# A change to a kernel

A Trainium2 kernel in raw Bass. Each change is traced through the code before it is run; then its result is given, and at the end why.

## The inputs

From the reference program:

~~~python
D_MODEL = 1024
BATCH = 1
SEQ = 512
DEPTH = 2
NORM_EPS = 1e-6
ROPE_BASE = 10000.0
RW_HEADS = 4
RW_HEAD_DIM = 64
RW_DIM = RW_HEADS * RW_HEAD_DIM
RW_DECAY_RANK = 32
RW_A_RANK = 32
RW_V_RANK = 32
RW_GATE_RANK = 64
RW_GN_EPS = 64e-5
RW_IN = 3 * RW_DIM + RW_DECAY_RANK + RW_A_RANK + RW_GATE_RANK
RET_HEADS = 4
RET_HEAD_DIM = 64
RET_DIM = RET_HEADS * RET_HEAD_DIM
RET_CHUNK = 128
RET_IN = 4 * RET_DIM
MLA_HEADS = 8
MLA_NOPE = 64
MLA_ROPE = 32
MLA_V = 64
MLA_Q_RANK = 384
MLA_KV_RANK = 256
MLA_DIM = MLA_HEADS * MLA_V
MLA_IN = MLA_Q_RANK + MLA_KV_RANK + MLA_ROPE
ATTN_BLOCK = 128
IN_DIM = RW_IN + RET_IN + MLA_IN
MIX_DIM = RW_DIM + RET_DIM + MLA_DIM
D_FF = -(-(8 * D_MODEL) // (3 * 256)) * 256
N_EVEN = (DEPTH + 1) // 2
N_ODD = DEPTH // 2
RG_WIDTH = D_MODEL
RG_HEADS = 8
RG_HEAD_DIM = RG_WIDTH // RG_HEADS
RG_CONV = 4
RG_C = 8.0
RG_CONV_LEFT = 2
SC_WIDTH = D_MODEL
SC_CONV = 3
SC_CONV_LEFT = 1
EVEN_IN = 2 * RG_WIDTH + 4 * SC_WIDTH
GLA_HEADS = 4
def setup_inputs(seed=0):
    out = dict(first_inputs(seed))
    for name, value in second_inputs(seed + 1).items():
        if name != "x":
            out[name + "_2"] = value
    return out
def setup_inputs(seed=0):
    import zlib
    import numpy as np
    out = dict(_drawn_inputs(seed))
    spreads = {}
    factors = {'rw_gn_b': 3.125,
     'rw_v0': 28.192,
     'mla_q_norm': 3.71,
     'rg_gate_b_2': 8.0,
     'rw_v1': 6.404,
     'rw_v2': 6.641}
    for name, (base, spread) in spreads.items():
        noise = np.random.default_rng([zlib.crc32(name.encode()), seed]).standard_normal(out[name].shape)
        drawn = base * np.exp(spread * noise) if base else spread * noise
        out[name] = jnp.asarray(drawn.astype(out[name].dtype))
    for name, factor in factors.items():
        out[name] = (out[name] * factor).astype(out[name].dtype)
    return out
~~~

## The kernel

This version passes the check below. Parts that the changes do not touch are left out, as marked.

~~~python
from collections import deque
from contextlib import ExitStack
import numpy as np
import concourse.bass as bass
from concourse import mybir
ALU = mybir.AluOpType
ACT = mybir.ActivationFunctionType
F32 = mybir.dt.float32
F32R = mybir.dt.float32r
I32 = mybir.dt.int32
AX_X = mybir.AxisListType.X
P = 128
D = 1024
T = 512
NT = T // P
DT = D // P
# ... lines 17 to 23 left out
RW_CHUNK = 64
# ... lines 25 to 36 left out
GLA_CHUNK = 64
# ... lines 38 to 79 left out
def constants():
# ... lines 81 to 92 left out
    at, to = (i % RW_CHUNK)[:, None], np.arange(RW_CHUNK)[None, :]
# ... lines 94 to 125 left out
        for half in range(2):
# ... lines 127 to 134 left out
        for half in range(2):
# ... lines 136 to 150 left out
        for half in range(2):
# ... lines 152 to 155 left out
        for half in range(2):
# ... lines 157 to 179 left out
        for half in range(2):
# ... lines 181 to 213 left out
        for half in range(2):
# ... lines 215 to 262 left out
        self.sem, self.value = None, 0
    def up(self, sem):
        self.given[id(sem)] = self.given.get(id(sem), 0) + 1
        self.sem, self.value = sem, self.given[id(sem)]
        return sem
    def next(self, sem, n=1):
        self.seen[id(sem)] = self.seen.get(id(sem), 0) + n
        return self.seen[id(sem)]
def two_blocks(nc, x_in, pos_in, slabs_in, par_in, small_in, gates_in, con_in, gain_in, out):
    with ExitStack() as ctx:
# ... lines 273 to 301 left out
        epsilon = sb("epsilon", [P, 5])
# ... lines 303 to 307 left out
        def A(t, n=1):
            return arena[:, t:t + n, :]
        FIRST_HALF = slice(0, DT * P)
        SECOND_HALF = slice(DT * P, 2 * DT * P)
        def R(t):
            return arena_split[:, t, :]
        def flat(t, n):
            return arena[:, t:t + n, :].rearrange("p a b -> p (a b)")
        def cst(name):
            o, n = CON[name]
            return con[:, o:o + n]
        def pr(name, m=0):
            o, _ = PAR[name]
            return par[:, o + m:o + m + 1]
# ... lines 322 to 330 left out
        high_ready, parts_ready = sem("high_ready"), sem("parts_ready")
        slab_loaded = [sem(f"slab_loaded{i}") for i in range(SLOTS)]
        psum_ready, act_released, dve_released = sem("psum_ready"), sem("act_released"), sem("dve_released")
        act_done, dve_done, pool_done = sem("act_done"), sem("dve_done"), sem("pool_done")
        released = {"act": act_released, "dve": dve_released}
        square_ready = sem("square_ready")
        residual_square_ready = sem("residual_square_ready")
        odd_squares_summed = sem("odd_squares_summed")
        square_used = sem("square_used")
        squares_summed = sem("squares_summed")
# ... lines 341 to 348 left out
        residual_ready = sem("residual_ready")
# ... lines 350 to 403 left out
        slab_index = {name: n for n, (name, _) in enumerate(plan)}
        split_slabs = [name for name, _ in plan]
        split_index = {name: n for n, name in enumerate(split_slabs)}
        HN_HIGH, HN_LOW = 31, 39
        FN_HIGH, FN_LOW = list(range(37, 45)), [10, 11, 12, 30, 31, 32, 47, 48]
        LAT_HIGH, LAT_LOW = [47, 48, 49, 50, 51], [25, 26, 27, 28, 52]
        HN_HIGHS, HN_LOWS = list(range(HN_HIGH, HN_HIGH + DT)), list(range(HN_LOW, HN_LOW + DT))
        MIX_ORDER = (4, 5, 6, 7, 2, 3, 0, 1)
        MIX_HIGH = {4: 33, 5: 34, 6: 35, 7: 36, 2: 45, 3: 46, 0: 25, 1: 26}
        EVEN_ORDER = (8, 9, 10, 11, 12, 13, 14, 0, 1, 2, 3, 4, 5, 6, 7, 15)
# ... lines 414 to 416 left out
        slab_group, slab_freed = {}, {}
        book = {}
# ... lines 419 to 461 left out
            return A((46, 28)[hd % 2])[:, 0, :]
        def gla_mix(m):
            return m // 2 + 4 * (m % 2)
        def token_h(j, n):
            if j < 2:
                return trig[:, 2 * j + n, :]
            o = CON["decay"][0] + (2 * (j - 2) + n) * T
# ... lines 469 to 480 stand in the diff
        def q_tile(hd):
            return (hd + MLA_H // 2) % MLA_H
        def probabilities(u):
            return A(47 + u % P_TILES)[:, 0, 0:(u % NT + 1) * P]
        def turned(l, hd):
            side = (ring_high_plain, ring_low_plain)[hd % 2]
            slot = (split_index[f"q_nope{l}"] + hd // 2) % SLOTS
            return side[:, slot, :].rearrange("p (j t) -> p j t", t=T)
        def finished(key):
            return book[key][0] + 1
        def bank(key):
            return banks[bank_of[key]]
# ... lines 493 to 495 left out
        def taken(key):
            _, who, count = book[key]
            return released[who], count
        block = ctx.enter_context(nc.Block())
        @block.tensor
        def _(pe):
            cnt = Count()
            def open_bank(key):
                n = rotation.popleft()
                if n in last_user:
                    _, who, count = book[last_user[n]]
                    pe.wait_ge(released[who], count)
                bank_of[key] = n
                return banks[n]
            def enter(key, owner):
                owned[owner].append(key)
                book[key] = (len(order), owner, len(owned[owner]))
                order.append(key)
                last_user[bank_of[key]] = key
                rotation.append(bank_of[key])
            def group(key, owner):
                b = open_bank(key)
                enter(key, owner)
                return b
# ... lines 520 to 533 left out
            def split_slab(name):
                slab_group[slab_index[name]] = len(order)
                n = split_index[name]
                pe.wait_ge(slab_split, n + 1)
                return ring_high[:, n % SLOTS, :], ring_low[:, n % SLOTS, :]
            def product(out, weight, right, start, stop):
                pe.matmul(out, weight[0], right[0], start=start, stop=False)
                pe.matmul(out, weight[0], right[1], start=False, stop=False)
                return pe.matmul(out, weight[1], right[0], start=False, stop=stop)
# ... lines 543 to 551 left out
            def split_tiles(pair_of_views, first, kt):
                high, low = pair_of_views
                return [(high[:, first + k * P:first + (k + 1) * P], low[:, first + k * P:first + (k + 1) * P])
                        for k in range(kt)]
# ... lines 556 to 562 left out
            hn_parts = parts(HN_HIGHS, HN_LOWS)
# ... lines 564 to 568 left out
            def pair(name, keys, owners, step=None, between=None, rights=None):
                for n, (key, owner) in enumerate(zip(keys, owners)):
                    split_gemm(key, owner, split_tiles(split_slab(name), n * DT * P, DT), rights or hn_parts,
                               step if n == 0 else None)
                    if n == 0 and between:
                        between()
            def parts_step(k):
                pe.wait_ge(parts_ready, cnt.next(parts_ready))
            def token_major(keys, names, width, between=None):
                held = [open_bank(key) for key in keys]
# ... lines 579 to 593 left out
            def norm_sum(tag):
                pe.wait_ge(ones_loaded, 16)
                pe.wait_ge(squares_summed, cnt.next(squares_summed))
                gemm(("ss", tag), "act", rows, [cst("ones")], [A(51)[:, 0, :]])
# ... lines 598 to 718 left out
            def rwkv(l, beside):
# ... lines 720 to 751 left out
                def turned_inverse(n, hp):
                    bk = group(("X", l, n, hp), "act")
# ... lines 754 to 769 left out
                def by_token(name, left, right, hp):
                    bk = group((name, l, hp), "act")
# ... lines 772 to 873 left out
                for c in range(1, NC - 1):
                    if c in (3, 5):
                        beside(2)
                    bk = group(("st", l, c), "dve")
# ... lines 878 to 911 left out
            for l in range(DEPTH):
# ... lines 913 to 939 left out
                mix = dict(zip(MIX_ORDER, parts([MIX_HIGH[k] for k in MIX_ORDER], MIX_ORDER)))
                def out_weights(m):
                    return split_tiles(split_slab(f"out{l}_{m // 2}"), (m % 2) * DT * P, DT)
                held = {}
                early = [(k, m) for k in MIX_ORDER[:-2] for m in range(2)]
                def out_product(k, m):
                    if m not in held:
                        held[m] = open_bank(("o", l, m)), out_weights(m)
                    bk, w = held[m]
# ... lines 949 to 974 left out
                for half in range(2):
                    for j in range(half * FH, (half + 1) * FH):
                        if j == 0:
                            both = split_slab(f"gu{l}_0")
                            split_gemm(("up", l, 0), "dve", split_tiles(both, DT * P, DT), fn_parts, parts_step)
                            norm_sum(("ffn", l))
                            split_gemm(("gate", l, 0), "act", split_tiles(both, 0, DT), fn_parts)
                            slab_group[slab_index[f"gu{l}_0"]] = len(order) - 1
                        else:
                            pair(f"gu{l}_{j}", [("gate", l, j), ("up", l, j)], ["act", "dve"], rights=fn_parts)
                    for m in range(DT):
                        split_gemm(("down", l, m, half), "dve", split_tiles(split_slab(f"down{l}_{m}_{half}"), 0, FH),
                                   parts(FF_HIGH, FF_LOW), parts_step if m == 0 else None)
            def norm_sum_both():
                pe.wait_ge(squares_summed, cnt.next(squares_summed))
                gemm(("ss", "even"), "act", rows, [cst("ones")], [A(10)[:, 0, :]])
                gemm(("ss", "final"), "act", rows, [cst("ones")], [A(51)[:, 0, :]])
# ... lines 992 to 1000 left out
            pair("even_xa_za0", [("xa", 0), ("za", 0)], ["dve", "act"], parts_step, norm_sum_both)
            for m in range(DT):
                if m:
                    rg_gates(m)
                pair(f"even_xb_gc{m}", [("xb", m), ("gc", m)], ["dve", "dve"])
                if m == 0:
                    rg_gates(0)
                if m < DT - 1:
# ... lines 1009 to 1042 stand in the diff
                pe.wait_ge(*taken(("gv", 0, NT - 1)))
                b = group("lr", "dve")
                for j in range(NT):
                    js = slice(j * P, (j + 1) * P)
                    mm = pe.transpose(b[:, js], A(GATE_TOKEN)[:, 0, js], cst("ident"))
                mm.then_inc(psum_ready, 1)
            def gla_gates(hd):
                pe.wait_ge(*taken("lr"))
                ways = [group(("gz", hd, d), "dve") for d in range(2)]
                o = GLR + hd * P
                for j in range(NT):
                    js = slice(j * P, (j + 1) * P)
                    for d, b in enumerate(ways):
                        r = slice(GATE_ROWS * d, GATE_ROWS * d + 1 + GATE_RANK)
                        mm = pe.matmul(b[:, js], A(24)[r, 0, js], small[r, o:o + P], start=(j == 0), stop=(j == NT - 1))
                mm.then_inc(psum_ready, 2)
            def gla_sums(hd):
                for d in range(2):
                    pe.wait_ge(*taken(("gz", hd, d)))
                ways = [group(("gc", hd, half), "act") for half in range(2)]
                for d in range(2):
                    for j in range(NT):
                        for half, b in enumerate(ways):
                            r = slice(GLA_CHUNK * half, GLA_CHUNK * (half + 1))
                            o = (d * NT + j) * GLA_CHUNK
                            mm = pe.matmul(b[:, o:o + GLA_CHUNK], gla_t(hd, d, 0)[r, j * P:(j + 1) * P],
                                           cst(("sum_forward", "sum_backward")[d])[r], start=(d == 0 and j == 0),
                                           stop=(d == 1 and j == NT - 1))
                mm.then_inc(psum_ready, 2)
            def values_of(n, between=None):
# ... lines 1073 to 1088 left out
                    mm = pe.matmul(b[:, :], cst("ones"), gla_square_tile(hd, eh), start=(eh == 0), stop=(eh == 1))
                mm.then_inc(psum_ready, 1)
            def gla_scores(hd):
                long, short = (group(("gs", hd, n), "dve") for n in range(2))
                early, late = slice(0, GLA_CHUNK), slice(GLA_CHUNK, P)
                for j in range(NT):
                    js = slice(j * P, (j + 1) * P)
                    ss = slice(j * GLA_CHUNK, (j + 1) * GLA_CHUNK)
# ... lines 1097 to 1173 left out
            mix = parts([16 + k for k in range(DT)], [gla_mix(k) for k in range(DT)])
            def token_mix(k, j):
                return [m[:, j * P:(j + 1) * P] for m in mix[k]]
            for n in range(2):
                w = []
                held = [group(("oo", j, n), "dve") for j in range(NT)]
# ... lines 1180 to 1203 left out
        def _(act):
            cnt = Count()
            f = act.activation
            def copy_out(key, dst, rows=slice(0, P), n=T, scale=1.0, func=ACT.Copy):
                act.wait_ge(psum_ready, finished(key))
                b = bank(key)
                f(dst, b[rows, 0:n], func, scale=scale).then_inc(cnt.up(act_released), 1)
            def inverse_root(key, to, n, eps=0):
                act.wait_ge(psum_ready, finished(key))
                b = bank(key)
                f(to, b[:, :], ACT.Ln, bias=epsilon[:, eps:eps + 1], scale=1.0 / n).then_inc(cnt.up(act_done), 1)
                act.wait_ge(cnt.sem, cnt.value)
                f(to, to, ACT.Exp, scale=-0.5).then_inc(cnt.up(act_released), 1)
# ... lines 1217 to 1225 left out
            def prepare(name, slabs=SLOTS):
                for n in range(len(splits), min(split_index[name] + slabs, len(split_slabs))):
                    slab, cols = plan[slab_index[split_slabs[n]]]
                    at = slab_index[slab]
                    act.wait_ge(slab_loaded[at % SLOTS], 16 * (at // SLOTS + 1))
                    if n >= SLOTS:
                        old = split_slabs[n - SLOTS]
                        act.wait_ge(*slab_freed.get(old, (psum_ready, slab_group[slab_index[old]] + 1)))
                    f(ring_high[:, n % SLOTS, 0:cols], ring[:, at % SLOTS, 0:cols],
                      ACT.Copy).then_inc(cnt.up(slab_high_ready), 1)
                    splits.append(slab)
# ... lines 1237 to 1248 left out
            for l in range(DEPTH):
# ... lines 1250 to 1261 left out
                if l == 0:
                    prepare(f"in{l}_k")
                    for n in range(2):
# ... lines 1265 to 1267 left out
                        f(trig[:, 2 * n + 1, :], trig[:, 2 * n, :], ACT.Sin,
                          scale=con[:, o + n:o + n + 1]).then_inc(cnt.up(act_done), 1)
# ... lines 1270 to 1290 left out
                for j in range(NT):
                    act.wait_ge(psum_ready, finished(("rv", l, j)))
                    b = bank(("rv", l, j))
                    f(A(KEY_TOKEN)[:, 0, j * P + 64:j * P + 96], b[:, RW_DIM:RV_WIDTH], ACT.Copy,
                      scale=rstd_token[:, j:j + 1]).then_inc(cnt.up(act_done), 1)
                    f(A(21 + j // 2)[:, 0, j % 2 * RW_DIM:(j % 2 + 1) * RW_DIM], b[:, 0:RW_DIM], ACT.Copy,
                      scale=rstd_token[:, j:j + 1]).then_inc(cnt.up(act_released), 1)
# ... lines 1298 to 1337 left out
                for u in range(MLA_H * NT + 4):
# ... lines 1339 to 1354 left out
                    if u < MLA_H * NT:
# ... lines 1356 to 1359 left out
                        f(probabilities(u), bank(("s", l, u))[:, 0:(u % NT + 1) * P], ACT.Exp, bias=stat[:, 1, u:u + 1],
                          scale=-1.0, accum_out=stat[:, 2, u:u + 1]).then_inc(cnt.up(act_released), 1)
# ... lines 1362 to 1446 left out
                act.wait_ge(square_used, cnt.next(square_used))
# ... lines 1448 to 1452 left out
                for half in range(2):
                    for j in range(half * FH, (half + 1) * FH):
                        prepare(f"gu{l}_{j}")
                        if l == 0 and j == 2:
                            act.wait_ge(lam_exp_ready, cnt.next(lam_exp_ready))
                            f(sp_t[:, 0, :], sp_t[:, 0, :], ACT.Exp, scale=-1.0).then_inc(cnt.up(lam_ready), 1)
# ... lines 1459 to 1468 left out
                for m in range(DT):
                    prepare(f"down{l}_{m}_1")
                    act.wait_ge(*taken(("down", l, m, 1)))
                    if l == DEPTH - 1:
                        if m >= 2:
                            act.wait_ge(gained_used, cnt.next(gained_used))
                        f(A(8 + m % 2)[:, 0, :], h[:, m, :], ACT.Square, scale=pr("final_norm", m)).then_inc(cnt.up(act_done), 1)
# ... lines 1476 to 1478 left out
                act.wait_ge(square_used, cnt.next(square_used))
# ... lines 1480 to 1483 left out
            def recurrence(m):
                for d in range(2):
                    for g in range(2):
# ... lines 1487 to 1490 left out
                        f(A(26 + 2 * d + g)[:, 0, :], b[:, :], ACT.Sigmoid,
                                     bias=pr("gate_b", (d * 2 + g) * DT + m)).then_inc(cnt.up(act_released), 1)
# ... lines 1493 to 1495 left out
                for d in range(2):
                    r = A(26 + 2 * d)[:, 0, :]
                    f(A(48 + d)[:, 0, :], r, ACT.Tanh, scale=splus[:, d * DT + m:d * DT + m + 1]).then_inc(cnt.up(act_done), 1)
                    f(rg_a(d), r, ACT.Exp, scale=sp_t[:, 1, d * DT + m:d * DT + m + 1]).then_inc(cnt.up(act_done), 1)
                act.wait_ge(cnt.sem, cnt.value)
                for d in range(2):
                    f(A(26 + 2 * d)[:, 0, :], rg_a(d), ACT.Square).then_inc(cnt.up(conv_padded), 1)
# ... lines 1503 to 1525 left out
            for k in EVEN_ORDER[0:7]:
                mix_high(k)
            act.wait_ge(psum_ready, finished(("zb", DT - 1)))
            act.wait_ge(mix_even_ready, cnt.next(mix_even_ready, 2))
            for k in EVEN_ORDER[7:11]:
                mix_high(k)
            scaled_silu(("zb", DT - 1), A(25)[:, 0, :])
            for k in EVEN_ORDER[11:15]:
                mix_high(k)
            prepare("even_out0")
# ... lines 1536 to 1558 stand in the diff
            def gla_logs(hd):
                for d in range(2):
                    act.wait_ge(psum_ready, finished(("gz", hd, d)))
                    z = gla_t(hd, d, 1)
                    f(z, bank(("gz", hd, d))[:, :], ACT.Abs).then_inc(cnt.up(act_done), 1)
                    act.wait_ge(cnt.sem, cnt.value)
                    f(z, z, ACT.Exp, scale=-1.0).then_inc(cnt.up(act_done), 1)
                    act.wait_ge(cnt.sem, cnt.value)
                    f(z, z, ACT.Ln, bias=1.0).then_inc(cnt.up(gla_log_ready), 1)
            def gla_exps(hd):
                for half in range(2):
                    act.wait_ge(psum_ready, finished(("gc", hd, half)))
                    for d in range(2):
                        cum = bank(("gc", hd, half))[:, d * 256:(d + 1) * 256].rearrange("p (j t) -> p j t", t=GLA_CHUNK)
                        end = GLA_CHUNK - 1 if d == 0 else 0
                        f(halves(gla_t(hd, d, 1))[:, :, half, :], cum, ACT.Exp, scale=1 / 16.0).then_inc(cnt.up(act_done), 1)
                        f(halves(gla_t(hd, d, 2))[:, :, half, :], cum, ACT.Exp, scale=-1 / 16.0).then_inc(cnt.up(act_done), 1)
                        filled = cnt.value
                        f(gla_dec[:, hd % 3, d, :].rearrange("p (j s) -> p j s", s=2)[:, :, half], cum[:, :, end],
                          ACT.Exp, scale=1 / 16.0).then_inc(cnt.up(act_released if d else act_done), 1)
                act.wait_ge(act_done, filled)
                for d in range(2):
                    middle = GLA_CHUNK - 1 if d == 0 else GLA_CHUNK
                    f(gla_pair(hd, d)[:, :, middle::P], cst("ones")[:, 0:2 * NT].rearrange("p (a j) -> p a j", a=2),
                      ACT.Copy).then_inc(cnt.up(gla_exps_ready), 1)
            def gla_values(n):
                skip = 2 * GATE_RANK if n == 0 else 0
                o = n * GV_WIDTH - 2 * GATE_RANK + skip
                for j in range(NT):
                    act.wait_ge(psum_ready, finished(("gv", n, j)))
                    b = bank(("gv", n, j))
                    if n == 0:
                        for d in range(2):
                            at = j * P + GATE_ROWS * d + 1
                            f(A(GATE_TOKEN)[:, 0, at:at + GATE_RANK], b[:, d * GATE_RANK:(d + 1) * GATE_RANK], ACT.Copy,
                              scale=rstd_token[:, j:j + 1]).then_inc(cnt.up(act_done), 1)
                    f(gv(j)[:, o:o + GV_WIDTH - skip], b[:, skip:GV_WIDTH], ACT.Copy,
                      scale=rstd_token[:, j:j + 1]).then_inc(cnt.up(act_released), 1)
# ... lines 1597 to 1620 left out
            def gla_out(hd):
                if hd >= 2:
                    act.wait_ge(gla_o_used, cnt.next(gla_o_used))
                for eh in range(2):
                    act.wait_ge(psum_ready, finished(("go", hd, eh)))
                    b = bank(("go", hd, eh))
                    f(gla_out_tile(hd, eh), b[:, :], ACT.Copy).then_inc(cnt.up(act_done), 1)
                    f(gla_square_tile(hd, eh), b[:, :], ACT.Square).then_inc(cnt.up(act_released), 1)
# ... lines 1629 to 1663 left out
            for n in range(2):
                for j in range(NT):
# ... lines 1666 to 1669 left out
                    if n == 0:
                        f(out_rstd[:, 0, j:j + 1], out_squares[:, j, 0:1], ACT.Identity, bias=epsilon[:, 0:1],
                          scale=1.0 / D).then_inc(cnt.up(act_done), 1)
                        if j == NT - 1:
                            prepare("odd_out1_0")
                    else:
                        f(out_rstd[:, 1, j:j + 1], out_squares[:, j, 1:2], ACT.Ln, bias=out_rstd[:, 0, j:j + 1],
                          scale=1.0 / D).then_inc(cnt.up(act_done), 1)
# ... lines 1678 to 1680 left out
        def _(dve):
            cnt = Count()
            tt, stt, ts, cp = dve.tensor_tensor, dve.scalar_tensor_tensor, dve.tensor_scalar, dve.tensor_copy
            MUL, ADD, SUB, MAX, MIN = ALU.mult, ALU.add, ALU.subtract, ALU.max, ALU.min
            def sum_squares(before=None):
                acc = A(51)[:, 0, :]
                for m in range(DT):
                    if before:
                        before(m)
                    dve.wait_ge(square_ready, cnt.next(square_ready))
                    sq = A(49 + m % 2)[:, 0, :]
                    sig = squares_summed if m == DT - 1 else square_used
                    if m:
                        dve.wait_ge(cnt.sem, cnt.value)
                        tt(acc, acc, sq, ADD).then_inc(cnt.up(sig), 1)
                    else:
                        cp(acc, sq).then_inc(cnt.up(sig), 1)
# ... lines 1698 to 1711 left out
            def prepare(name, slabs=SLOTS):
                for n in range(len(splits), min(split_index[name] + slabs, len(split_slabs))):
                    slab, cols = plan[slab_index[split_slabs[n]]]
                    at = slab_index[slab] % SLOTS
                    dve.wait_ge(slab_high_ready, cnt.next(slab_high_ready))
                    tt(ring_low[:, n % SLOTS, 0:cols], ring[:, at, 0:cols], ring_high[:, n % SLOTS, 0:cols].bitcast(F32),
                       SUB).then_inc(cnt.up(slab_split), 1)
                    splits.append(slab)
# ... lines 1720 to 1722 left out
            def gained_low(m, gain, dst, high):
                dve.wait_ge(high_ready, cnt.next(high_ready))
                stt(R(dst), h[:, m, :], gain, R(high).bitcast(F32), MUL, SUB).then_inc(cnt.up(parts_ready), 1)
# ... lines 1726 to 1739 left out
            def residual(key, slab_of, gain, highs, lows, gained=False):
                acc = A(51)[:, 0, :]
# ... lines 1742 to 1763 left out
            def recurrence_rates():
# ... lines 1765 to 1778 left out
                sq = stat[:, 0, 0:2 * DT]
# ... lines 1780 to 1795 left out
            for l in range(DEPTH):
# ... lines 1797 to 1927 left out
                between = {2 * NT: lambda: decay_scan(0), 4 * NT: lambda: decay_scan(1), 6 * NT: decay_before}
# ... lines 1929 to 2140 left out
            for m in range(DT):
                stt(h[:, m, :], h[:, m, :], pr("final_norm", m), A(28)[:, 0, :], MUL, MUL).then_inc(cnt.up(dve_done), 1)
# ... lines 2143 to 2148 left out
            def gated_inputs(m):
# ... lines 2150 to 2154 left out
                for d in range(2):
                    dve.wait_ge(conv_padded, cnt.next(conv_padded))
                    t = A(48 + d)[:, 0, :]
                    stt(t, A(26 + 2 * d)[:, 0, :], 1.0, t, ADD, MUL).then_inc(cnt.up(sqrt_ready), 1)
            def gated(m):
                for d in range(2):
# ... lines 2161 to 2165 left out
                    dve.tensor_tensor_scan(A(50 + d)[:, 0, step], rg_a(d)[:, step], i[:, step], 0.0,
                                                  MUL, ADD).then_inc(cnt.up(gated_ready if d else dve_done), 1)
                dve.wait_ge(gated_ready, m + 1)
                dve.wait_ge(cnt.sem, cnt.value)
                tt(A(50)[:, 0, :], A(50)[:, 0, :], A(51)[:, 0, :], ADD).then_inc(cnt.up(dve_done), 1)
                dve.wait_ge(cnt.sem, cnt.value)
                tt(A(m)[:, 0, :], A(50)[:, 0, :], A(21 + m % 2)[:, 0, :], MUL).then_inc(cnt.up(mix_even_ready), 1)
            def convolved(m):
# ... lines 2174 to 2177 left out
                ts(ua, xa[:, 0:T], pr("conv_w", m), pr("conv_b", m), MUL, ADD).then_inc(cnt.up(dve_done), 1)
                for k in range(1, 4):
                    dve.wait_ge(cnt.sem, cnt.value)
                    stt(ua, xa[:, k:k + T], pr("conv_w", k * DT + m), ua, MUL, ADD).then_inc(cnt.up(conv_ready if k == 3 else dve_done), 1)
# ... lines 2182 to 2184 left out
            def short_conv(m):
# ... lines 2186 to 2191 left out
                ts(c, xg[:, 0:T], pr("sc_w", m), None, MUL).then_inc(cnt.up(dve_done), 1)
                for k in range(1, 3):
                    dve.wait_ge(cnt.sem, cnt.value)
                    stt(c, xg[:, k:k + T], pr("sc_w", k * DT + m), c, MUL, ADD).then_inc(cnt.up(dve_done), 1)
# ... lines 2196 to 2199 left out
            for m in range(DT):
# ... lines 2201 to 2219 left out
                if last:
                    for k in EVEN_ORDER[0:7]:
# ... lines 2222 to 2225 left out
                if last:
                    for k in EVEN_ORDER[7:11]:
                        mix_low(k)
                dve.wait_ge(cnt.sem, cnt.value)
                dve.wait_ge(*taken(("zb", m)))
                tt(yb, yb, A(25)[:, 0, :], MUL).then_inc(cnt.up(silu_used), 1)
            for k in EVEN_ORDER[11:15]:
# ... lines 2233 to 2255 stand in the diff
            for m in range(8):
                dve.wait_ge(psum_ready, finished(("qk", m)))
                stt(A(m)[:, 0, :], bank(("qk", m))[:, :], P ** -0.5 if m < 4 else 1.0, rstd[:, :], MUL,
                    MUL).then_inc(cnt.up(dve_released), 1)
                prepare(f"odd_qk{m // 2}")
            dve.memset(A(GATE_TOKEN)[:, 0, :], 1.0).then_inc(cnt.up(gate_ones_ready), 1)
            norm_columns("odd")
            def gla_log_gates(hd):
                for d in range(2):
                    dve.wait_ge(gla_log_ready, cnt.next(gla_log_ready))
                    stt(gla_t(hd, d, 0), bank(("gz", hd, d))[:, :], 0.0, gla_t(hd, d, 1), MIN, SUB).then_inc(cnt.up(dve_released), 1)
            def gla_decayed(hd):
                for d in range(2):
                    dve.wait_ge(gla_exps_ready, cnt.next(gla_exps_ready))
                    kst, q, k = (gla_t(hd, d, i) for i in range(3))
                    dve.wait_ge(*taken(("qk", 7)))
# ... lines 2272 to 2285 left out
            def gla_masked(hd):
# ... lines 2287 to 2296 left out
                tt(within, bank(("gs", hd, 1))[:, 0:256].rearrange("p (j t) -> p j t", t=GLA_CHUNK),
                   cst("gla_short")[:, None, :].broadcast_to((P, NT, GLA_CHUNK)), MUL).then_inc(cnt.up(dve_released), 1)
                dve.wait_ge(cnt.sem, cnt.value)
                for half in range(2):
                    r = slice(GLA_CHUNK * half, GLA_CHUNK * (half + 1))
                    own = halves(pt)[r, :, half, :]
                    tt(own, own, within[r], ADD).then_inc(cnt.up(gla_pt_ready if half else dve_done), 1)
            def gla_states(hd):
                dve.wait_ge(psum_ready, finished(("gkv", hd, 0)))
                both = (flat(35, 3) if hd % 2 else ring_low_plain[:, OUT_SLOT, :])[:, 0:512]
                cp(both, bank(("gkv", hd, 0))[:, :]).then_inc(cnt.up(dve_released), 1)
                for step in range(1, NT - 1):
# ... lines 2309 to 2311 left out
                    for d in range(2):
                        j = step if d == 0 else NT - 1 - step
                        stt(gla_state(hd, d, step + 1), gla_state(hd, d, step), gla_through[:, hd % 3, d, j:j + 1],
                            b[:, d * 256:(d + 1) * 256], MUL, ADD).then_inc(cnt.up(dve_released if d else dve_done), 1)
            def gla_gated(hd):
                dve.wait_ge(*taken(("gss", hd)))
                for eh in range(2):
                    o = gla_out_tile(hd, eh)
                    stt(o, o, pr("gla_norm", eh), gla_root_tile(hd), MUL, MUL).then_inc(cnt.up(dve_done), 1)
# ... lines 2321 to 2324 left out
                if hd < 2:
                    dve.wait_ge(cnt.sem, cnt.value)
                    cp(stat[:, 0, 0:1], stat[:, 1, 0:1]).then_inc(cnt.up(gla_o_used), 1)
# ... lines 2328 to 2334 left out
            cp(A(24)[0:2 * GATE_ROWS, 0, :], bank("lr")[0:2 * GATE_ROWS, :]).then_inc(cnt.up(dve_released), 1)
# ... lines 2336 to 2376 left out
            for n in range(2):
                for j in range(NT):
# ... lines 2379 to 2383 left out
                    else:
                        dve.wait_ge(cnt.sem, cnt.value)
                        dve.wait_ge(out_rstd_ready, cnt.next(out_rstd_ready))
                        for half in range(2):
                            y = out_tile(j, half)
                            stt(y, y, out_rstd[:, 2, j:j + 1], token_h(j, half), MUL, ADD).then_inc(cnt.up(output_ready), 1)
        @block.gpsimd
        def _(pool):
            cnt = Count()
            total, sq = A(51)[:, 0, :], A(50)[:, 0, :]
            pool.wait_ge(slab_split, 1)
            for m in range(DT):
                pool.wait_ge(x_loaded[m // 2], 16)
                if m:
                    pool.wait_ge(cnt.sem, cnt.value)
                    pool.tensor_tensor(sq, h[:, m, :], h[:, m, :], ALU.mult).then_inc(cnt.up(pool_done), 1)
                    pool.wait_ge(cnt.sem, cnt.value)
                    pool.tensor_tensor(total, total, sq, ALU.add).then_inc(
                        cnt.up(squares_summed if m == DT - 1 else pool_done), 1)
                else:
                    pool.tensor_tensor(total, h[:, m, :], h[:, m, :], ALU.mult).then_inc(cnt.up(pool_done), 1)
            pool.wait_ge(con_loaded, 16)
            for l in range(DEPTH):
                for to, m in ((0, 1), (0, 2), (QT, QT + 1)):
# ... lines 2408 to 2410 left out
                    pool.tensor_tensor(A(to)[:, 0, :], A(to)[:, 0, :], A(m)[:, 0, :], ALU.add).then_inc(
# ... lines 2412 to 2420 left out
                if l:
                    pool.tensor_tensor(first, first, v, ALU.subtract).then_inc(cnt.up(pool_done), 1)
                    pool.wait_ge(*taken(("vgate", l, 1)))
                    pool.wait_ge(cnt.sem, cnt.value)
                    pool.tensor_tensor(first, first, gate, ALU.mult).then_inc(cnt.up(pool_done), 1)
                    pool.wait_ge(cnt.sem, cnt.value)
                    pool.tensor_tensor(v, v, first, ALU.add).then_inc(cnt.up(values_ready), 1)
# ... lines 2428 to 2435 left out
                pool.wait_ge(r_decayed, cnt.next(r_decayed))
                pool.wait_ge(k_decayed, l + 1)
                pool.wait_ge(inverse_ready, 2 * (l + 1))
                pool.tensor_tensor(chunked(27), chunked(12), end, ALU.mult).then_inc(cnt.up(k_carried), 1)
                pool.wait_ge(psum_ready, finished(("MV", l, 1)))
                for n in range(2):
                    diagonal = A(51 + n)[:, 0, :].rearrange("p (j a d) -> p j a d", a=2, d=RW_HD)
                    eye = cst("ident_heads")[:, None, None, :].broadcast_to((P, NT, 2, RW_HD))
# ... lines 2444 to 2457 stand in the diff
            sp.dma_start(h[:, 0:2, :], x_in[:, 0:2, :]).then_inc(x_loaded[0], 16)
            sp.dma_start(par[:, :], par_in).then_inc(par_loaded, 16)
            at = 0
            def turn(to, source, size, count, tiles, signal):
                for n in range(count):
                    o = n ^ 1
                    base = 64 if tiles == 1 else 0
                    sp.dma_start(A(to, tiles)[base + n * size:base + (n + 1) * size],
                                 A(source, tiles)[base + o * size:base + (o + 1) * size]).then_inc(signal, 16)
            layer_of = {f(l): (f, l) for l in range(DEPTH) for f in (krope_slot, ret_slot, qrope_slot)}
            for n, (name, cols) in enumerate(plan):
                where, l = layer_of.get(name, (None, None))
                if where is krope_slot:
                    sp.wait_ge(krope_scaled, l + 1)
                    turn(5, 30, 16, 2, 1, krope_turned)
                if where is ret_slot:
# ... lines 2474 to 2476 left out
                if where is qrope_slot:
# ... lines 2478 to 2532 left out
~~~

## The check

Each version is built for the chip and then run in the instruction-level simulator with its race detector on. The run must end, and the outputs must be finite and agree with the reference within bounds. A version can fail by a data race, a semaphore race, a deadlock, NaN or inf, wrong values, a read of memory that it has not written, or a refusal by the build. The simulator fills memory that was never written with NaN and refuses most reads of bytes that still belong to an earlier tile.

## Change 1, to the kernel above

~~~diff
--- before.py
+++ after.py
@@ -469,12 +469,14 @@
             return con[:, o:o + T]
         OUT_GAIN, OUT_TILE = 51, 8
         KEY_TOKEN, GATE_TOKEN = 6, 47
+        SUM_AFTER = 7
         def krope_slot(l):
             return f"q_nope{l}"
         def ret_slot(l):
             return f"kv_up{l}"
         def qrope_slot(l):
             return f"out{l}_1"
+        TOKENS = (slice(0, T // 2), slice(T // 2, T))
         T_OWNER = ("dve", "act", "act", "act")
         P_TILES = 6
         VALUE_UNITS = {0: (0,), 2: (1,), 4: (2, 3)}
@@ -1009,34 +1011,65 @@
                     pair(f"even_xa_za{m + 1}", [("xa", m + 1), ("za", m + 1)], ["dve", "act"])
                 pair(f"even_gb_zb{m}", [("gb", m), ("zb", m)], ["dve", "act"])
             mix = dict(zip(EVEN_ORDER, parts([EVEN_HIGH[k] for k in EVEN_ORDER], EVEN_ORDER)))
-            for m in range(DT):
+            for m in range(DT - 1):
                 w = split_tiles(split_slab(f"even_out{m}"), 0, 2 * DT)
                 split_gemm(("eo", m), "act", [w[k] for k in EVEN_ORDER], [mix[k] for k in EVEN_ORDER],
                            parts_step if m == 0 else None)
-            norm_sum("even_post")
+            def half_norm_sum(half):
+                ts = TOKENS[half]
+                pe.wait_ge(squares_summed, cnt.next(squares_summed))
+                b = group(("ss", "even_post", half), "act")
+                pe.matmul(b[:, ts], cst("ones"), A(51)[:, 0, ts], start=True, stop=True).then_inc(psum_ready, 1)
+            w = split_tiles(split_slab(f"even_out{DT - 1}"), 0, 2 * DT)
+            for half, ts in enumerate(TOKENS):
+                b = open_bank(("eo", DT - 1, half))
+                for n, k in enumerate(EVEN_ORDER):
+                    mm = product(b[:, ts], w[k], tuple(x[:, ts] for x in mix[k]), n == 0, n == 2 * DT - 1)
+                    if half and n == SUM_AFTER:
+                        half_norm_sum(0)
+                enter(("eo", DT - 1, half), "act")
+                mm.then_inc(psum_ready, 1)
+            slab_group[slab_index[f"even_out{DT - 1}"]] = book["eo", DT - 1, 1][0]
             held = []
             for n in range(4):
-                w = split_tiles(split_slab(f"odd_qk{n // 2}"), n % 2 * DT * P, DT)
-                held.append((group(("qk", n), "dve"), w))
-            def odd_product(n, k):
+                w = split_tiles(split_slab("odd_qk0"), n % 2 * DT * P, DT) if n < 2 else None
+                held.append((open_bank(("qk", n)), w))
+            def odd_product(n, half, k):
                 bk, w = held[n]
-                mm = product(bk[:, :], w[k], hn_parts[k], k == 0, k == DT - 1)
-                if k == DT - 1:
+                if w is None:
+                    w = split_tiles(split_slab("odd_qk1"), n % 2 * DT * P, DT)
+                    held[n] = bk, w
+                ts = TOKENS[half]
+                mm = product(bk[:, ts], w[k], tuple(x[:, ts] for x in hn_parts[k]), half == 0 and k == 0,
+                             half == 1 and k == DT - 1)
+                if half and k == DT - 1:
+                    enter(("qk", n), "dve")
                     mm.then_inc(psum_ready, 1)
-            later = [(n, k) for k in range(DT) for n in (2, 3)]
             for k in range(DT):
                 parts_step(k)
                 for n in range(2):
-                    odd_product(n, k)
-                odd_product(*later.pop(0))
-            for n, k in later:
-                odd_product(n, k)
+                    odd_product(n, 0, k)
+                if k == 2:
+                    half_norm_sum(1)
+            later = [(n, half, k) for half in range(2) for k in range(DT) for n in (2, 3)]
+            for n, half, k in later[:2 * DT]:
+                odd_product(n, half, k)
+            del later[:2 * DT]
+            for k in range(DT):
+                parts_step(k)
+                for n in range(2):
+                    odd_product(n, 1, k)
+                if k < 4:
+                    odd_product(*later.pop(0))
+            for n, half, k in later:
+                odd_product(n, half, k)
             for n in range(2):
                 slab_group[slab_index[f"odd_qk{n}"]] = book["qk", 2 * n + 1][0]
             def odd_norm_sum():
-                pe.wait_ge(odd_squares_summed, 1)
+                pe.wait_ge(odd_squares_summed, 2)
                 gemm(("ss", "odd"), "act", rows, [cst("ones")], [A(8)[:, 0, :]])
-            pair("odd_qk2", [("qk", 4), ("qk", 5)], ["dve"] * 2, None, odd_norm_sum)
+            pair("odd_qk2", [("qk", 4), ("qk", 5)], ["dve"] * 2)
+            odd_norm_sum()
             pair("odd_qk3", [("qk", 6), ("qk", 7)], ["dve"] * 2)
             norm_columns("odd")
             def gate_rows():
@@ -1536,23 +1569,46 @@
             act.wait_ge(silu_used, cnt.next(silu_used))
             mix_high(EVEN_ORDER[15])
             act.preload_act_table_set(ROOTS)
-            def outputs(name, tag, slab_of, base):
-                for m in range(DT):
-                    prepare(slab_of(m))
-                    copy_out((name, m), A(base + m)[:, 0, :])
-                    if m >= 2:
-                        act.wait_ge(square_used, cnt.next(square_used))
-                    act.wait_ge(cnt.sem, cnt.value)
-                    f(A(49 + m % 2)[:, 0, :], A(base + m)[:, 0, :], ACT.Square).then_inc(cnt.up(square_ready), 1)
-                act.wait_ge(square_used, cnt.next(square_used))
-                if name == "eo":
+            for m in range(DT - 1):
+                prepare(f"even_out{m}")
+                copy_out(("eo", m), A(16 + m)[:, 0, :])
+                if m >= 2:
+                    act.wait_ge(square_used, cnt.next(square_used))
+                act.wait_ge(cnt.sem, cnt.value)
+                f(A(49 + m % 2)[:, 0, :], A(16 + m)[:, 0, :], ACT.Square).then_inc(cnt.up(square_ready), 1)
+            prepare(f"even_out{DT - 1}")
+            act.wait_ge(square_used, cnt.next(square_used))
+            def last_output(half):
+                ts = TOKENS[half]
+                act.wait_ge(psum_ready, finished(("eo", DT - 1, half)))
+                b = bank(("eo", DT - 1, half))
+                f(A(49 + (DT - 1) % 2)[:, 0, ts], b[:, ts], ACT.Square).then_inc(cnt.up(square_ready), 1)
+                f(A(16 + DT - 1)[:, 0, ts], b[:, ts], ACT.Copy).then_inc(cnt.up(act_released), 1)
+            def half_root(half):
+                ts = TOKENS[half]
+                act.wait_ge(psum_ready, finished(("ss", "even_post", half)))
+                to = A(52)[:, 0, ts]
+                f(to, bank(("ss", "even_post", half))[:, ts], ACT.Ln, bias=epsilon[:, 0:1], scale=1.0 / D).then_inc(
+                    cnt.up(act_done), 1)
+                act.wait_ge(cnt.sem, cnt.value)
+                f(to, to, ACT.Exp, scale=-0.5).then_inc(cnt.up(act_released), 1)
+            def odd_high(m, half):
+                ts = TOKENS[half]
+                act.wait_ge(residual_ready, cnt.next(residual_ready))
+                f(R(HN_HIGHS[m])[:, ts], h[:, m, ts], ACT.Copy, scale=pr("odd_pre", m)).then_inc(cnt.up(high_ready), 1)
+                f(A(m)[:, 0, ts], h[:, m, ts], ACT.Square).then_inc(cnt.up(residual_square_ready), 1)
+            last_output(0)
+            half_root(0)
+            for m in range(DT):
+                odd_high(m, 0)
+                if m == 1:
+                    last_output(1)
+                if m == 2:
                     prepare("odd_qk0")
-                inverse_root(("ss", tag), A(52)[:, 0, :], D)
-            outputs("eo", "even_post", lambda m: f"even_out{m}", 16)
+                if m == 4:
+                    half_root(1)
             for m in range(DT):
-                act.wait_ge(residual_ready, cnt.next(residual_ready))
-                f(R(HN_HIGHS[m]), h[:, m, :], ACT.Copy, scale=pr("odd_pre", m)).then_inc(cnt.up(high_ready), 1)
-                f(A(m)[:, 0, :], h[:, m, :], ACT.Square).then_inc(cnt.up(residual_square_ready), 1)
+                odd_high(m, 1)
             prepare("odd_qk2")
             inverse_root(("ss", "odd"), rstd[:, :], D)
             prepare("odd_qk3")
@@ -2233,23 +2289,47 @@
                 mix_low(k)
             prepare("even_out0")
             mix_low(EVEN_ORDER[15])
-            def post_norm(tag, gain, signal, slab_of, base, pre=None):
-                sum_squares(lambda m: prepare(slab_of(m)))
-                if pre:
-                    prepare("odd_qk0")
-                dve.wait_ge(*taken(("ss", tag)))
+            acc = A(51)[:, 0, :]
+            for m in range(DT - 1):
+                prepare(f"even_out{m}")
+                dve.wait_ge(square_ready, cnt.next(square_ready))
+                sq = A(49 + m % 2)[:, 0, :]
+                if m:
+                    dve.wait_ge(cnt.sem, cnt.value)
+                    tt(acc, acc, sq, ADD).then_inc(cnt.up(square_used), 1)
+                else:
+                    cp(acc, sq).then_inc(cnt.up(square_used), 1)
+            others_summed = cnt.value
+            prepare(f"even_out{DT - 1}")
+            def last_square(half):
+                ts = TOKENS[half]
+                dve.wait_ge(square_ready, cnt.next(square_ready))
+                dve.wait_ge(square_used, others_summed)
+                tt(acc[:, ts], acc[:, ts], A(49 + (DT - 1) % 2)[:, 0, ts], ADD).then_inc(cnt.up(squares_summed), 1)
+            def odd_input(half, between):
+                ts = TOKENS[half]
+                dve.wait_ge(*taken(("ss", "even_post", half)))
                 gained = []
                 for m in range(DT + 2):
                     if m < DT:
-                        y = A(base + m)[:, 0, :]
-                        stt(y, y, pr(gain, m), A(52)[:, 0, :], MUL, MUL).then_inc(cnt.up(dve_done), 1)
+                        y = A(16 + m)[:, 0, ts]
+                        if m == DT - 1:
+                            dve.wait_ge(*taken(("eo", m, half)))
+                        stt(y, y, pr("even_post", m), A(52)[:, 0, ts], MUL, MUL).then_inc(cnt.up(dve_done), 1)
                         gained.append(cnt.value)
                     if 1 <= m <= DT:
                         dve.wait_ge(dve_done, gained[m - 1])
-                        tt(h[:, m - 1, :], h[:, m - 1, :], A(base + m - 1)[:, 0, :], ADD).then_inc(cnt.up(signal), 1)
-                    if pre and m >= 2:
-                        gained_low(m - 2, pr(pre, m - 2), HN_LOWS[m - 2], HN_HIGHS[m - 2])
-            post_norm("even_post", "even_post", residual_ready, lambda m: f"even_out{m}", 16, "odd_pre")
+                        tt(h[:, m - 1, ts], h[:, m - 1, ts], A(16 + m - 1)[:, 0, ts], ADD).then_inc(cnt.up(residual_ready), 1)
+                    if m >= 2:
+                        k = m - 2
+                        dve.wait_ge(high_ready, cnt.next(high_ready))
+                        stt(R(HN_LOWS[k])[:, ts], h[:, k, ts], pr("odd_pre", k), R(HN_HIGHS[k])[:, ts].bitcast(F32), MUL,
+                            SUB).then_inc(cnt.up(parts_ready), 1)
+                    if m in between:
+                        between[m]()
+            last_square(0)
+            odd_input(0, {3: lambda: last_square(1), 4: lambda: prepare("odd_qk0")})
+            odd_input(1, {})
             prepare("odd_qk2")
             dve.wait_ge(*taken(("ss", "odd")))
             cp(stat[:, 0, 0:1], stat[:, 1, 0:1]).then_inc(cnt.up(rstd_token_ready), 1)
@@ -2444,14 +2524,13 @@
                     ends = decay_end[:, :, n::2].rearrange("p a j -> p j a")[:, :, :, None].broadcast_to((P, NT, 2, RW_HD))
                     pool.tensor_tensor(diagonal, eye, ends, ALU.mult).then_inc(cnt.up(end_diagonal_ready if n else pool_done), 1)
             total = A(8)[:, 0, :]
-            pool.wait_ge(residual_square_ready, DT)
-            for m in range(DT):
-                if m:
-                    pool.wait_ge(cnt.sem, cnt.value)
-                    pool.tensor_tensor(total, total, A(m)[:, 0, :], ALU.add).then_inc(
-                        cnt.up(odd_squares_summed if m == DT - 1 else pool_done), 1)
-                else:
-                    pool.tensor_copy(total, A(m)[:, 0, :]).then_inc(cnt.up(pool_done), 1)
+            pool.wait_ge(residual_square_ready, 2 * DT)
+            for half, ts in enumerate(TOKENS):
+                for m in range(1, DT):
+                    if m > 1:
+                        pool.wait_ge(cnt.sem, cnt.value)
+                    pool.tensor_tensor(total[:, ts], total[:, ts] if m > 1 else A(0)[:, 0, ts], A(m)[:, 0, ts],
+                                       ALU.add).then_inc(cnt.up(odd_squares_summed if m == DT - 1 else pool_done), 1)
         @block.sync
         def _(sp):
             cnt = Count()
~~~

### Trace

**1. Hunks in order.**
- Shared: `SUM_AFTER = 7`; `TOKENS` splits T=512 into columns 0–255 and 256–511.
- PE: `eo` 7 becomes two half groups in two banks. `ss even_post` becomes two groups. `qk` 0–3 are filled by halves, `odd_qk1` is fetched late, and `odd_norm_sum` moves after `qk5` and waits for 2.
- ACT: `outputs` is unrolled, with `last_output`, `half_root` and `odd_high` by half. It touches A(16..23), A(49), A(50), A(52), A(0..7) and tiles 31–38.
- DVE: `post_norm` becomes `last_square` and `odd_input`. It touches A(51), A(16..23), h and tiles 39–46.
- Pool: sums by half into A(8), waiting for 16 squares.

**2. PSUM numbering on PE.** `finished` is an index in `order`, so each `enter` must match the order of `psum_ready` increments.
- eo7h0 enters and increments at its end. During eo7h1, after n=7, `half_norm_sum(0)` enters and increments. Only then does eo7h1 enter and increment. With eo6 at i, they are i+1, i+2, i+3 in issue order.
- Next comes ss1 after k=2. qk0 and qk1 enter at half 1, k=7; qk2 and qk3 enter at the end of `later`, each beside its `then_inc`.
- MATMULs start and complete in program order, as the Trainium skill's TensorE page states, so the counts agree.

**3. Banks.** Assume eight in rotation, since the declaration is left out. With eo0..eo6 in b1..b7, eo7h0 takes b0, eo7h1 b1 and ss0 b2.
- The queue is then b3..b7, b0, b2, b1. qk0–3 take b3..b6 (eo2..eo5), ss1 takes b7 (eo6), qk4 b0, qk5 b2, ss odd b1, qk6 b7, qk7 b3.
- Each waits on a release that ACT or DVE reaches without needing that group; qk7 waits for qk0's release, which needs only ss odd and qk0.
- ACT's owned order is eo7h0, ss0, eo7h1, ss1, ss odd. Its release order is `last_output(0)`, `half_root(0)`, `last_output(1)`, `half_root(1)`, `inverse_root`. These match.

**4. Accumulation bits.** Does half 1 of qk add onto stale data? Only half 0, k=0 has start true. The Trainium skill's PSUM page says `first_mm` clears the bits of the whole 2 KiB bank, so columns 256–511 have clear bits and the first half-1 matmul overwrites. eo7's halves and both sums have their own banks, each with its own start. No ACT read shares a bank with a running matmul.

**5. Early overwrites.** ACT now starts `odd_high(0, 0)` after ss0, while eo7h1 still runs. Could it overwrite mix operands?
- PE reads A(0..15) as lows, and highs from `EVEN_HIGH` tiles (left out).
- ACT writes `R(HN_HIGHS[m])[:, ts]` and `A(m)[:, 0, ts]` with ts = 0–255; DVE writes lows in the same columns. eo7h1 reads `x[:, ts]` with 256–511. eo0..6 and eo7h0 were complete before ss0.
- The same holds for A(23) in `last_output(0)`, whatever tile the highs use.
- Half-1 writes follow `half_root(1)` and DVE's half-1 residuals; ss1 follows eo7h1. The column split holds.

**6. Square buffers.** DVE increments `square_used` for m=0..6, seven times. ACT waits at m=2..6 and once more: six.
- A(50) takes square 7 and was last read by the add of m=5, the sixth increment. Covered.
- One increment is left unconsumed; a later `cnt.next(square_used)` would be one short, and no printed later line has one.
- `square_ready` gives 7+2 and DVE takes 7+2. `last_square` waits `others_summed`, captured before `prepare` can change `cnt`. `squares_summed` gives two and PE takes two.

**7. Interlock of the three engines.** DVE m=2 gives residual 3 and waits high 1. At m=3 it gives residual 4, waits high 2, then runs `last_square(1)`.
- ACT after `odd_high(1,0)` runs `last_output(1)`, needing only eo7h1. PE reaches that once `half_norm_sum(0)` has passed.
- ACT `odd_high(2,0)` needs residual 3, then runs `prepare("odd_qk0")`; its oldest slab wait is on even_out7, and `slab_group` is overwritten with eo7h1's index, already met.
- DVE at m=4 gives residual 5, waits high 3, signals part 3, then prepares `odd_qk0`.
- PE passes k=2 with part 3 and does ss1. ACT `half_root(1)` follows `odd_high(4,0)`, which needs residual 5, already given at m=4.
- Half 1 starts on `taken` of ss1. parts, high and residual each count 16 on both sides.

**8. Slabs.** `odd_qk0` is fetched before the loop. `prepare("even_out7")` reaches it if SLOTS is at least 2 (the value is left out). `odd_qk1` is fetched only after half 0, when both prepares have been issued. `prepare("odd_qk2")` waits for qk1 and qk3, whose indices are corrected after the loop. PE needs nothing later to finish them.

**9. `later`.** The list has 32 items. The first 16 are half 0, all k. Then one pops at each k=0..3, using parts 0, 0, 1, 1, all arrived. The remaining 12 end with (2,1,7) and (3,1,7).

**10. ACT and DVE data.** Square and Copy in `last_output` read one bank, and the release sits on the later Copy; the PSUM page calls ACT's queue strict FIFO. DVE also waits `taken(("eo", m, half))` before A(23). Each stt into A(16+m) is awaited through `dve_done` before the h add. The stt into `R(HN_LOWS[k])` in `odd_input` reads h after high_ready, which follows residual_ready. A(52) halves are disjoint.

**11. Pool.** It waits for 16. m=1 forms A(0)+A(1); m=2..7 each wait for the previous result. Half 1, m=1 writes other columns, so its missing wait costs nothing. `odd_squares_summed` reaches 2 after half 1, and PE waits 2. A(8) is no longer a mix operand by then. DVE overwrites A(0..7) only after ss odd.

**12. Names and legality.** `ts` is local in the DVE helpers, so `dve.tensor_scalar` survives. 256-column operands are legal for one bank; Pool touches SBUF only. The key `("ss", "even_post")` is gone; no printed line still uses it, and left-out DMA lines cannot be checked.

**13. Weighing.** No fault was found. The riskiest access is the write of half-0 columns of mix tiles during eo7h1; it closes on `tuple(x[:, ts] for x in mix[k])`. What remains is left-out users of `square_used` or the old key. The forecast is a pass.

Verdict before the run: it passes the check (chance of passing: 87 in 100).

### Result

The version passed the check.

## Why change 1 passed

A near version deadlocked:

~~~text
DeadlockException: Deadlock detected!
simulate(): machine quiescent with 76 timeline(s) still parked — deadlock:
  core 0 I-10149: parked on SemWait { wait: SyncWait { sync_type: semaphore, id: 117, ant_name: Some("parts_ready"), wait_mode: sem_ge_imm, wait_value: Some(132), wait_reg: None }, receive_overhead_ns: 29 }
  core 0 I-
~~~

From that version to this one:

~~~diff
--- before.py
+++ after.py
@@ -1034,5 +1034,5 @@
             for n in range(4):
                 w = split_tiles(split_slab("odd_qk0"), n % 2 * DT * P, DT) if n < 2 else None
-                held.append((group(("qk", n), "dve"), w))
+                held.append((open_bank(("qk", n)), w))
             def odd_product(n, half, k):
                 bk, w = held[n]
@@ -1044,4 +1044,5 @@
                              half == 1 and k == DT - 1)
                 if half and k == DT - 1:
+                    enter(("qk", n), "dve")
                     mm.then_inc(psum_ready, 1)
             for k in range(DT):
~~~

`finished(key)` returns `book[key][0] + 1`, the position at which `enter` ran. The rule comes from the code: `enter` order must equal the order of the `psum_ready` increments. The delicate place is the second half sum, which runs between the opening and the completion of "qk" 0 to 3. Here `open_bank(("qk", n))` only takes the bank, and `enter(("qk", n), "dve")` stands beside `mm.then_inc(psum_ready, 1)` at the last half-1 step. So `("ss", "even_post", 1)` directly follows `("eo", DT - 1, 1)` in both orders.

The near version used `group(("qk", n), "dve")`, which enters four keys at once. The sum's `finished` value was then four higher than the count reached when it completed. `half_root(1)` on ACT waits for those four, they wait for half-1 parts, and the parts need `half_root(1)` through DVE. The stall shows even before half 1: ACT runs `odd_high(5, 0)` only after `half_root(1)`, so DVE never gets the sixth half-0 high and never signals the sixth half-0 part. The message shows a wait on "parts_ready" for 132; likely this is PE's half-0 `parts_step` at k=5, but the message names no line and is cut off. The two differing hunks are exactly this move.

On a chip. No chip run of this version is shown, and a pass in the simulator leaves that open.

The trace in hindsight. The forecast was right. Step 2 decided it: it compared `enter` order with increment order and placed the second sum before qk0.

Step 7 is false in three counts. "DVE m=2 gives residual 3": the add uses `m - 1`, so m=2 gives 2. "At m=3 it gives residual 4": it gives 3. "residual 5, already given at m=4": m=4 gives 4, and 5 comes at m=5. The conclusion survives: at m=5 DVE gives residual 5 before waiting for high 4, and `odd_high(4, 0)` then leads to `half_root(1)`.

Steps 3, 5, 8 and 12 rested partly on left-out lines: the bank count, the `EVEN_HIGH` tiles, `SLOTS`, and users of the old key. The pass settles these for the simulator only.

To carry over. When a group is kept open while another group completes, check that bookkeeping which turns position into a semaphore value is entered in completion order; here that is beside the increment, and not when the bank is opened.
